# A change to a kernel

A Trainium2 kernel in Tile. Each change is traced through the code before it is run; then its result is given, and at the end why.

## The inputs

From the reference program:

~~~python
D_MODEL = 1024
BATCH = 1
SEQ = 1024
DEPTH = 1
HEAD_DIM = 64
D_MIX = D_MODEL
GDN_HEADS = (D_MIX // 2) // HEAD_DIM
GDN_WIDTH = GDN_HEADS * HEAD_DIM
SWA_Q_HEADS = (D_MIX - GDN_WIDTH) // HEAD_DIM
SWA_KV_HEADS = 2
SWA_GROUP = SWA_Q_HEADS // SWA_KV_HEADS
SWA_WIDTH = SWA_Q_HEADS * HEAD_DIM
SWA_KV_WIDTH = SWA_KV_HEADS * HEAD_DIM
WINDOW = 128
CONV_WIDTH = 4
CHUNK = 64
D_FF = ((8 * D_MODEL // 3 + 255) // 256) * 256
PROJ_WIDTH = 4 * GDN_WIDTH + 2 * GDN_HEADS + SWA_WIDTH + 2 * SWA_KV_WIDTH
EPS = 1e-6
kernel_name = 'hymba_gdn_swa_adaln'
_drawn_inputs = setup_inputs
def setup_inputs(seed: int = 0) -> dict:
    key = jax.random.key(seed)
    ks = jax.random.split(key, 20)
    f32 = jnp.float32
    nrm = lambda k, shape, scale: jax.random.normal(k, shape, f32) * scale
    gain = lambda k, shape: 1.0 + 0.1 * jax.random.normal(k, shape, f32)
    a_init = jax.random.uniform(ks[6], (DEPTH, GDN_HEADS), f32, 1.0, 16.0)
    dt = jnp.exp(jax.random.uniform(ks[7], (DEPTH, GDN_HEADS), f32, np.log(1e-3), np.log(1e-1)))
    return {
        'x': nrm(ks[0], (BATCH, SEQ, D_MODEL), 1.0),
        'c': nrm(ks[1], (BATCH, D_MODEL), 1.0),
        'w_ada': nrm(ks[2], (DEPTH, D_MODEL, 6 * D_MODEL), D_MODEL ** -0.5),
        'b_ada': nrm(ks[3], (DEPTH, 6 * D_MODEL), 0.1),
        'norm1_w': gain(ks[4], (DEPTH, D_MODEL)),
        'w_in': nrm(ks[5], (DEPTH, D_MODEL, PROJ_WIDTH), D_MODEL ** -0.5),
        'conv_w': nrm(ks[8], (DEPTH, CONV_WIDTH, 1, 3 * GDN_WIDTH), CONV_WIDTH ** -0.5),
        'a_log': jnp.log(a_init),
        'dt_bias': dt + jnp.log(-jnp.expm1(-dt)),
        'gdn_norm_w': gain(ks[9], (DEPTH, HEAD_DIM)),
        'q_norm_w': gain(ks[10], (DEPTH, HEAD_DIM)),
        'k_norm_w': gain(ks[11], (DEPTH, HEAD_DIM)),
        'sinks': nrm(ks[12], (DEPTH, SWA_Q_HEADS), 1.0),
        'w_out': nrm(ks[13], (DEPTH, D_MIX, D_MODEL), D_MIX ** -0.5),
        'norm2_w': gain(ks[14], (DEPTH, D_MODEL)),
        'w_gate': nrm(ks[15], (DEPTH, D_MODEL, D_FF), D_MODEL ** -0.5),
        'w_up': nrm(ks[16], (DEPTH, D_MODEL, D_FF), D_MODEL ** -0.5),
        'w_down': nrm(ks[17], (DEPTH, D_FF, D_MODEL), D_FF ** -0.5),
    }
def setup_inputs(seed=0):
    import zlib
    import numpy as np
    out = dict(_drawn_inputs(seed))
    spreads = {}
    factors = {'q_norm_w': 5.361, 'k_norm_w': 5.981, 'sinks': 26.984}
    for name, (base, spread) in spreads.items():
        noise = np.random.default_rng([zlib.crc32(name.encode()), seed]).standard_normal(out[name].shape)
        drawn = base * np.exp(spread * noise) if base else spread * noise
        out[name] = __import__('jax').numpy.asarray(drawn.astype(out[name].dtype))
    for name, factor in factors.items():
        out[name] = (out[name] * factor).astype(out[name].dtype)
    return out
~~~

## The kernel

This version passes the check below. Parts that the changes do not touch are left out, as marked.

~~~python
from contextlib import ExitStack
import concourse.bass as bass
import concourse.tile as tile
from concourse import mybir
from concourse.masks import make_identity
from concourse._compat import with_exitstack
F32 = mybir.dt.float32
F32R = mybir.dt.float32r
BF16 = mybir.dt.bfloat16
I32 = mybir.dt.int32
AF = mybir.ActivationFunctionType
ALU = mybir.AluOpType
AX = mybir.AxisListType
PSUM = bass.MemoryType.PSUM
P = 128
T = 1024
TH = 512
D = 1024
KT = D // P
H = 8
HD = 64
NB = T // P
FF = 2816
FF_CHUNKS = (6, 6, 6, 4)
ADA_TAGS = "bcd" * 5 + "bcde" * 4 + "d"
ADA_ITER = 14
ADA_DVE = ()
VISITS_A = (6, 4, 4, 4, 8, 12, 8, 4, 4, 6, 2, 10, 8, 2, 4, 2, 8, 10)
VISITS_B = (2, 4, 8, 7, 15, 16, 2, 14, 4)
WARM = (36, 16, 24, 8, 0)
# ... lines 31 to 45 left out
NEG = -1.0e30
# ... lines 47 to 49 left out
def tile_hybrid_layer(
# ... lines 51 to 55 left out
    ada: bass.AP,
# ... lines 57 to 63 left out
):
    nc = tc.nc
    pe, dve, act, pool, sp = nc.tensor, nc.vector, nc.scalar, nc.gpsimd, nc.sync
    cp = ctx.enter_context(tc.tile_pool(name="cp", bufs=1))
    px = ctx.enter_context(tc.tile_pool(name="px", bufs=6))
    stacks = {"left": [], "right": []}
    def open_pool(name, bufs, side="left"):
        stacks[side].append(tc.alloc_tile_pool(name=name, bufs=bufs, side=side, reuse_waits="tile"))
        return stacks[side][-1]
    def close_pools(n, side="left"):
        for _ in range(n):
            stacks[side].pop().release()
# ... lines 76 to 80 left out
    P_BUFS = {"u": 2, "sw": 2, "q0": 1, "q1": 1, "qq": 2}
    def t4(name, shape=(P, T), tag=None, dt=F32):
        if tag is None:
            return px.tile(list(shape), dt, tag="s4", name=name)
        return (px if tag == "e" else p4).tile(list(shape), dt, tag="s4" + tag, name=name, bufs=2)
    def t2(name):
        return cp.tile([P, TH], F32, tag="scr", name=name, bufs=3)
    def bank(tag, name):
        return psp.tile([P, TH], F32, tag=tag, name=name, bufs=P_BUFS[tag])
    cnt = {"warm": 0, "sm": 0, "dense": 0, "all": 0}
    def sm(name, q=None):
        if q is None:
            q = cnt["sm"] % 4
            cnt["sm"] += 1
        return bank(("q0", "q1", "qq", "qq")[q], name)
# ... lines 96 to 101 left out
    def bc(ap, shape):
        return ap.broadcast_to(list(shape))
    def half(hf):
        return slice(hf * TH, hf * TH + TH)
    ctx.enter_context(tc.manual_schedule(engines={mybir.EngineType.PE}))
    ident = cp.tile([P, P], F32, name="ident")
    make_identity(nc, ident)
    ones1 = cp.tile([P, 1], F32, name="ones1")
    pool.memset(ones1, 1.0)
    onesbd = cp.tile([P, P], F32, name="onesbd")
# ... lines 112 to 114 left out
    tribd = cp.tile([P, P], F32, name="tribd")
    pool.affine_select(out=tribd, in_=onesbd, compare_op=ALU.is_ge, fill=0.0, base=0,
                       pattern=[[1, P]], channel_multiplier=-1)
    cmask = cp.tile([P, HD], F32, name="cmask")
    pool.memset(cmask, 0.0)
    for lo in (0, 64):
        pool.affine_select(out=cmask[lo:lo + 64], in_=cmask[lo:lo + 64], compare_op=ALU.is_ge,
                           fill=NEG, base=0, pattern=[[1, HD]], channel_multiplier=-1)
    xt, done = {}, {}
    def load_x(hf):
        for k in range(KT):
            if k % 2 == 0:
                xt[k // 2, hf] = t4(f"xt{k}_{hf}", (P, 2, TH), tag="abad"[2 * hf + k // 4])
            done["x"] = sp.dma_start(out=xt[k // 2, hf][:, k % 2], in_=xT[k, :, half(hf)])
    def xs(k, hf):
        return xt[k // 2, hf][:, k % 2]
    sml = cp.tile([P, SMALL], F32, name="sml")
    sp.dma_start(out=sml, in_=small)
    load_x(0)
    rv = cp.tile([P, 24], F32, name="rv")
    sp.dma_start(out=rv, in_=rowvec.partition_broadcast(P))
    o = 0
    b_ada = sml[:, o:o + 48]; o += 48
    n1w = sml[:, o:o + 8]; o += 8
# ... lines 139 to 143 left out
    c_col = sml[:, o:o + 8]; o += 8
# ... lines 145 to 147 left out
    def rsqrt(out, x, n, name):
        tmp = cp.tile([P, 3, 32], F32, tag="rsq", name=f"rsq_{name}", bufs=2)
# ... lines 150 to 159 left out
    def split(hi, lo, src, eng):
        act.activation(out=r(hi), in_=src, func=AF.Copy)
        last = eng.tensor_tensor(out=r(lo), in0=src, in1=hi, op=ALU.subtract)
        if eng is pool:
            done["pool"] = last
    def wunit(src, name, kt=KT, eng=None, parts=None, raw=None, steps=1):
        if parts is None:
            w = wp.tile([P, 2, KT, P], F32, tag="w", name=name)
            parts = w[:, 0], w[:, 1]
        if raw is None:
            raw = wp.tile([P, KT, P], F32, tag="wr", name=name + "r")
        sp.dma_start(out=raw[:, 0:kt], in_=src)
        for i in range(steps):
            ks_ = slice(i * kt // steps, (i + 1) * kt // steps)
            split(parts[0][:, ks_], parts[1][:, ks_], raw[:, ks_], eng or pool)
# ... lines 175 to 179 left out
    def wpart(w, k):
        return w[0][:, k], w[1][:, k]
    def unit(ps, w, rhs, nk=KT):
        for k in range(nk):
            mm3(ps, wpart(w, k), rhs(k), k == 0, k == nk - 1)
            if k < nk - 1:
                yield
    def run(gen):
        for _ in gen:
            pass
    modc = cp.tile([P, 48], F32, name="modc")
    a1 = cp.tile([P, KT], F32, name="a1")
# ... lines 192 to 227 stand in the diff
        rs = cp.tile([P, 4], F32, tag="rs", name=f"rs_{name}", bufs=2)
        rstd_done[name] = rsqrt(rs, ms, 4, name)
        return rs
    def rstd_row(rs, name, q=None):
        pr = sm(f"rowps_{name}", q)
        for i in range(4):
            pe.transpose(out=pr[:, i * P:(i + 1) * P], in_=bc(rs[:, i:i + 1], (P, P)), identity=ident)
        row = t2(f"row_{name}")
        done["row"] = act.activation(out=row, in_=pr, func=AF.Copy)
        return row
    rows, rstd_done = {}, {}
    ht = [p16.tile([P, 2, 2, T], F32, tag="s16", name=f"h{k}") for k in range(4)]
    def h_hl(hf):
        return lambda k: (ht[k // 2][:, k % 2, 0, half(hf)], ht[k // 2][:, k % 2, 1, half(hf)])
    def keep_warm(n):
        ps = sm(f"warm{cnt['warm']}", 3)
        cnt["warm"] += 1
        for _ in range(n):
            pe.transpose(out=ps[:, 0:P], in_=ident, identity=ident)
    def norm1_gen(hf, q):
        sq = {}
        for k in range(KT):
            if k in (0, 2):
                pair = t4(f"sq{k}_{hf}", (P, 2, TH))
            sq[k] = pair[:, k % 2] if k < 4 else t2(f"sq{k}_{hf}")
            act.activation(out=sq[k], in_=xs(k, hf), func=AF.Square)
            if k % 4:
                eng = pool if k < 4 else dve
                eng.tensor_tensor(out=sq[k // 4 * 4], in0=sq[k // 4 * 4], in1=sq[k], op=ALU.add)
# ... lines 257 to 259 left out
        ps = sm(f"ssps{hf}", q)
# ... lines 261 to 266 left out
    def modulate(hi, lo, out, x, row, a, sh, eng):
        if eng is dve:
            done["dve"] = dve.scalar_tensor_tensor(out=out, in0=x, scalar=a, in1=row, op0=ALU.mult, op1=ALU.mult)
            act.activation(out=r(hi), in_=out, func=AF.Identity, bias=sh)
            done["lo"] = dve.scalar_tensor_tensor(out=r(lo), in0=out, scalar=sh, in1=hi, op0=ALU.add, op1=ALU.subtract)
        else:
            done["pool"] = eng.tensor_tensor(out=out, in0=x, in1=row, op=ALU.mult)
            act.activation(out=r(hi), in_=out, func=AF.Identity, scale=a, bias=sh)
            act.activation(out=out, in_=out, func=AF.Identity, scale=a, bias=sh)
            done["lo"] = dve.tensor_tensor(out=r(lo), in0=out, in1=hi, op=ALU.subtract)
    def modulate1(k, hf, row):
        hi, lo = h_hl(hf)(k)
        modulate(hi, lo, xs(k, hf), xs(k, hf), row, a1[:, k:k + 1], modc[:, k:k + 1], dve if (k % 2 == 0 if hf else k in (0, 1, 2, 7)) else pool)
    ktok, vs, abt = None, None, cp.tile([P, NB, 16], F32, name="abt")
    def skv_mm(ps, i, k):
        hi, lo = h_hl(i // 4)(k)
        tk = slice((i % 4) * P, (i % 4) * P + P)
        mm3(ps[:, 0:NSK], (hi[:, tk], lo[:, tk]), (wk_hi[:, k], wk_lo[:, k]), k == 0, k == KT - 1)
    def skv_out(ps, i):
        act.activation(out=abt[:, i], in_=ps[:, 256:272], func=AF.Copy)
        act.activation(out=ktok[:, i], in_=ps[:, 0:128], func=AF.Copy)
        act.activation(out=vs[:, i], in_=ps[:, 128:256], func=AF.Copy)
    tails = cp.tile([P, 12, 3], F32, name="tails")
    kns, kq, vts = {}, {}, {}
    def conv(ps, out, ct, hf):
        w = convw[:, ct * 4:ct * 4 + 4]
        act.activation(out=out, in_=ps, func=AF.Copy, scale=w[:, 3:4])
# ... lines 294 to 302 left out
    def key_evac(p, hf, ps):
        if hf == 0:
            kns[p] = t4(f"kn{p}")
        out = kns[p][:, half(hf)]
        conv(ps, out, 4 + p, hf)
        act.activation(out=out, in_=out, func=AF.Silu)
    def query_evac(p, hf, ps):
        if hf == 0:
            kq[p] = p8.tile([P, NB, 256], F32, tag="s8", name=f"kq{p}")
        qt = t2(f"qt{p}_{hf}")
        conv(ps, qt, p, hf)
        act.activation(out=kq[p][:, 4 * hf:4 * hf + 4, 64:192], in_=qt.rearrange("p (b c) -> p b c", b=4), func=AF.Silu)
    def value_evac(p, hf, ps):
        if hf == 0:
            vts[p] = t4(f"v{p}")
        out = vts[p][:, half(hf)]
        conv(ps, out, 8 + p, hf)
        act.activation(out=out, in_=out, func=AF.Silu)
    ZD = tc.dram_tile([4, P, T], F32, name="ZD")
    def gate_evac(p, hf, ps):
        z = t2(f"z{p}_{hf}")
        act.activation(out=z, in_=ps, func=AF.Silu)
        sp.dma_start(out=ZD[p, :, half(hf)], in_=z)
    qss = {}
    def wquery_evac(p, hf, ps):
        if hf == 0:
            qss[p] = t4(f"qs{p}", tag="c")
        act.activation(out=qss[p][:, half(hf)], in_=ps, func=AF.Copy)
    BASE = {"gk": 0, "gq": 4, "gv": 8, "gz": 12, "sq": 16}
    EVAC = {"gk": key_evac, "gq": query_evac, "gv": value_evac, "gz": gate_evac, "sq": wquery_evac}
    def two_units(kinds, tags):
        w = [wunit(wmain[BASE[kind] + p], f"w_{kind}{p}") for kind, p in kinds]
        for hf in range(2):
            for i, (kind, p) in enumerate(kinds):
                yield from proj(kind, p, (hf,), w[i], tags)
    def proj(kind, p, halves=(0, 1), w=None, tags=("u", "sw")):
        if w is None:
            w = wunit(wmain[BASE[kind] + p], f"w_{kind}{p}_{halves[0]}")
        for hf in halves:
            ps = dbank(f"ps_{kind}{p}_{hf}", tags)
            yield from unit(ps, w, h_hl(hf))
            EVAC[kind](p, hf, ps)
            yield
    ATAG = ("ee", "cc", "dd", "ee", "cc", "dd", "ee", "cc")
    START = (("gk", 0), ("gk", 1), ("gq", 0), ("gq", 1))
    queue = {}
    def o(eng, fn, **kw):
        with ExitStack() as es:
            if eng in queue:
                es.enter_context(tc.issue_after(queue[eng].ins))
            queue[eng] = getattr(eng, fn)(**kw)
        return queue[eng]
# ... lines 355 to 364 stand in the diff
    def halves(w):
        return (w[:, 0:4], w[:, 4:8])
    pre1 = cp.tile([P, KT], F32, name="pre1")
    o(dve, "scalar_tensor_tensor", out=pre1, in0=b_ada[:, 8:16], scalar=1.0, in1=n1w, op0=ALU.add, op1=ALU.mult)
    wg, w_raw = {}, {}
    for u in (0, 1):
        w = wp.tile([P, 2, KT, P], F32, tag="w", name=f"w_s{u}")
        wg[u] = w[:, 0], w[:, 1]
        w_raw[u] = wp.tile([P, KT, P], F32, tag="wr", name=f"w_s{u}r")
    w = p8.tile([P, 2, KT, P], F32, tag="s8", name="w_s2")
    wg[2] = w[:, 0], w[:, 1]
    wk_raw = p8.tile([P, KT, NSK], F32, tag="s8", name="wk_raw")
    wk_lo = p8.tile([P, KT, NSK], F32, tag="s8", name="wk_lo")
    wk_hi = p8.tile([P, KT, NSK], F32, tag="s8", name="wk_hi")
    load_pair(0)
    sp.dma_start(out=w_raw[0], in_=wmain[0])
    sp.dma_start(out=w_raw[1], in_=wmain[1])
    sqk = {}
    for k in range(KT):
        if k % 2 == 0:
# ... lines 385 to 393 stand in the diff
    w4 = [t4(f"w_s3{x}", (P, KT, P)) for x in "hl"]
    wg[3] = w4[0], w4[1]
    w_raw[3] = t4("w_s3r", (P, KT, P))
    wsrc = {2: wmain[4], 3: wmain[5]}
    def load_w(u):
        if u == 4:
            sp.dma_start(out=wk_raw, in_=wskv)
        elif u == 5:
            with tc.issue_after(done["ada"].ins):
                load_x(1)
        else:
            sp.dma_start(out=w_raw[u], in_=wsrc[u])
    for u in LOADS[0]:
        load_w(u)
    load_pair(1)
    keep_warm(WARM[0])
# ... lines 410 to 416 stand in the diff
    keep_warm(WARM[1])
    for a, b, c in zip(halves(wg[0][0]), halves(wg[0][1]), halves(w_raw[0])):
        start_split(a, b, c)
    with tc.issue_after(queue[act].ins):
        rows[0] = rstd_row(rs, "n1_0", 0)
    queue[act] = done["row"]
    start_split(wg[1][0], wg[1][1], w_raw[1])
# ... lines 424 to 429 stand in the diff
        else:
            for i in range(3):
                skv_mm(ps_s[i], i, k)
# ... lines 433 to 445 stand in the diff
        else:
            o(act, "activation", out=r(hi), in_=x, func=AF.Identity, scale=a, bias=sh)
            o(act, "activation", out=x, in_=x, func=AF.Identity, scale=a, bias=sh)
    def start_lo(k):
        hi, lo = h_hl(0)(k)
        x = xs(k, 0)
        if k in START_DVE:
            o(dve, "scalar_tensor_tensor", out=r(lo), in0=x, scalar=modc[:, k:k + 1], in1=hi, op0=ALU.add, op1=ALU.subtract)
        else:
            o(dve, "tensor_tensor", out=r(lo), in0=x, in1=hi, op=ALU.subtract)
    have = []
    for k in range(KT + 1):
        if k < KT:
            if k + 2 < KT:
# ... lines 460 to 465 stand in the diff
                    start_split(wg[step[1]][0], wg[step[1]][1], w_raw[step[1]])
                elif step[0] == "m":
                    o(pool, "tensor_tensor", out=xs(step[1], 0), in0=xs(step[1], 0), in1=rows[0], op=ALU.mult)
                else:
# ... lines 470 to 485 stand in the diff
                    start_mm(new, kk)
        if k == KT - 1:
            for u in LOADS[7]:
                load_w(u)
    next(n1)
    with tc.issue_after(done["x"].ins):
        w_2 = [wunit(wmain[2], "w_gk2", parts=[t4(f"w_gk2{x}", (P, KT, P), tag="e") for x in "hl"]), wunit(wmain[6], "w_gq2")]
    def skv_unit(i):
        ps = dbank(f"ps_skv{i}")
        for k in range(KT):
            skv_mm(ps, i, k)
            if k < KT - 1:
# ... lines 498 to 503 left out
    for _ in range(START_FILL):
        next(first)
    next(n1)
    for k in range(KT):
# ... lines 508 to 513 left out
    def chain(*gens):
        for g in gens:
            yield from g
    def tok(name):
        return cp.tile([P, H, NB], F32, name=name)
    beta, ed = tok("beta"), tok("ed")
    gst = cp.tile([P, 4, 64], F32, name="gst")
# ... lines 521 to 523 left out
    decbc = cp.tile([P, 4, 16], F32, name="decbc")
    def token_gen():
        tsc = t4("tsc", (P, 16, H, NB), tag="a")
# ... lines 527 to 529 left out
        dve.tensor_tensor(out=xa, in0=abt[:, :, 0:8].rearrange("p b h -> p h b"),
                          in1=bc(dtb_r.unsqueeze(2), (P, H, NB)), op=ALU.add)
        act.activation(out=eb, in_=abt[:, :, 8:16].rearrange("p b h -> p h b"), func=AF.Exp, scale=-1.0)
# ... lines 533 to 549 left out
        dve.scalar_tensor_tensor(out=gt, in0=lp, scalar=-1.0, in1=bc(ealog.unsqueeze(2), (P, H, NB)),
                                 op0=ALU.mult, op1=ALU.mult)
        yield
        psg = sm("psg")
# ... lines 554 to 563 left out
        pst = sm("pst")
        for i in range(2):
            pe.transpose(out=pst[:, i * P:(i + 1) * P], in_=gst[:, 2 * i:2 * i + 2].rearrange("p a c -> p (a c)"), identity=ident)
        act.activation(out=grow, in_=pst[:, 0:256].rearrange("p (a t) -> p a t", a=2), func=AF.Copy)
        drow = cp.tile([P, 2], F32, name="drow")
# ... lines 569 to 576 left out
    def load_row(q, p, name):
        row = t4(name, tag="e")
        for j in range(2):
            sp.dma_start(out=row[j * 64:j * 64 + 64], in_=Rv[q, 2 * p + j].partition_broadcast(64))
        return row
# ... lines 582 to 585 left out
    rnq = cp.tile([P, 4, 2, NB], F32, name="rnq")
    def tok_sumsq(src, out, name, q=(None, None), copy=None):
        for g in range(2):
            ps = sm(f"pst_{name}{g}", q[g])
            for i in range(4):
                pe.transpose(out=ps[:, i * P:(i + 1) * P], in_=src(4 * g + i), identity=ident)
            sq = t2(f"sq_{name}{g}")
# ... lines 593 to 595 left out
            if copy is not None:
                act.activation(out=copy[:, half(g)], in_=ps, func=AF.Copy)
    def scale_rows(x, src, name, q=(None, None)):
        wide = t4(f"wide_{name}", (P, NB, 2, HD), tag="d")
        srcb = bc(src.rearrange("p j b -> p b j").unsqueeze(3), (P, NB, 2, HD))
        for g in range(2):
            act.activation(out=wide[:, 4 * g:4 * g + 4], in_=srcb[:, 4 * g:4 * g + 4], func=AF.Copy)
        for g in range(2):
            ps = sm(f"psr_{name}{g}", q[g])
            for i in range(4):
                pe.transpose(out=ps[:, i * P:(i + 1) * P], in_=wide[:, 4 * g + i].rearrange("p j d -> p (j d)"),
                             identity=ident)
            dve.tensor_tensor(out=x[:, half(g)], in0=x[:, half(g)], in1=ps, op=ALU.mult)
    gtok = gst[:, 2].rearrange("p (h b) -> p h b", h=H)
    ees = {}
    def pair_stats(p):
        kn = kns[p]
        ee = ees[p] = t4(f"ee{p}", (P, 2, NB, HD), tag="a")
# ... lines 614 to 617 left out
        pool.tensor_tensor(out=ee, in0=ee, in1=bc(gtok[:, 2 * p:2 * p + 2].unsqueeze(3), (P, 2, NB, HD)), op=ALU.subtract)
        eef = ee.rearrange("p j b c -> p (j b) c")
        dve.tensor_tensor(out=eef, in0=eef, in1=bc(cmask.unsqueeze(1), (P, 16, HD)), op=ALU.min)
        act.activation(out=ee, in_=ee, func=AF.Exp)
        st = cp.tile([P, 4, NB], F32, tag="st", name=f"st{p}", bufs=2)
        kd = t4(f"kd{p}", (P, NB, 2, HD), tag="b")
# ... lines 624 to 626 left out
        rn = cp.tile([P, 4, NB], F32, tag="rn", name=f"rn{p}", bufs=2)
# ... lines 628 to 630 left out
        fk = cp.tile([P, 2, NB], F32, tag="fk", name=f"fk{p}", bufs=2)
        dve.tensor_tensor(out=fk, in0=rn[:, 0:2], in1=ed[:, 2 * p:2 * p + 2], op=ALU.mult)
        pool.tensor_tensor(out=kd, in0=kd, in1=bc(fk.rearrange("p j b -> p b j").unsqueeze(3), (P, NB, 2, HD)), op=ALU.mult)
# ... lines 634 to 642 left out
    def pair_products(p):
        kn, kb, ee = kns.pop(p), kq.pop(p), ees.pop(p)
        for g in range(2):
            aq = t4(f"aq{p}{g}", (P, 2, 4, 2, HD), tag="c")
            for j in range(2):
                ps = sm(f"psA{p}{g}{j}")
# ... lines 649 to 656 left out
                dve.tensor_tensor(out=aq[:, j], in0=pv,
                                  in1=bc(ee[:, j, 4 * g:4 * g + 4].unsqueeze(2), (P, 4, 2, HD)), op=ALU.mult)
# ... lines 659 to 663 left out
        pool.tensor_tensor(out=kb8, in0=kb8, in1=bc(eg8, (P, 16, 2, HD)), op=ALU.mult)
# ... lines 665 to 674 left out
    def solve():
        lanes = [t4(f"lanes{g}", (P, 32, 32), tag="e") for g in range(2)]
# ... lines 677 to 680 left out
        tmp = t2("soltmp")
        for i in range(1, 31):
            n = i * (31 - i)
            tv = [tmp[:, g * 256:g * 256 + n].rearrange("p (k r) -> p k r", k=i) for g in range(2)]
            for g, L in enumerate(lanes):
                dve.tensor_tensor(out=tv[g], in0=bc(L[:, i, i + 1:32].unsqueeze(1), (P, i, 31 - i)),
                                  in1=bc(L[:, 0:i, i:i + 1], (P, i, 31 - i)), op=ALU.mult)
            for g, L in enumerate(lanes):
# ... lines 689 to 691 left out
        xn_ = t4("xnat", (P, 32, 32), tag="a")
# ... lines 693 to 696 left out
    def value_gen(p):
        vt = vts.pop(p)
        bv = t4(f"bv{p}", (P, NB, 2, HD), tag="b")
        for g in range(2):
            pt = sm(f"pt_v{p}{g}")
            for i in range(4):
                b = 4 * g + i
                pe.transpose(out=pt[:, i * P:(i + 1) * P], in_=vt[:, b * P:(b + 1) * P], identity=ident)
            dve.tensor_tensor(out=bv[:, 4 * g:4 * g + 4], in0=pt.rearrange("p (b j d) -> p b j d", b=4, j=2),
                              in1=bc(beta[:, 2 * p:2 * p + 2, 4 * g:4 * g + 4].rearrange("p j b -> p b j").unsqueeze(3),
# ... lines 707 to 709 left out
    wqk = cp.tile([P, 1], F32, name="wqk")
    dve.tensor_scalar(out=wqk, in0=qnw, scalar1=knw, scalar2=8.0, op0=ALU.mult, op1=ALU.mult)
    ks = []
    def key_gen():
        sqk = t4("sqk", (P, 16, HD), tag="c")
        kt3 = ktok.rearrange("p b (v d) -> p (b v) d", v=2)
        act.activation(out=sqk, in_=kt3, func=AF.Square)
        ssk = cp.tile([P, 16], F32, name="ssk")
        dve.tensor_reduce(out=ssk, in_=sqk, axis=AX.X, op=ALU.add)
        dve.tensor_scalar(out=ssk, in0=ssk, scalar1=HD * EPS, scalar2=None, op0=ALU.add)
        rnk = cp.tile([P, 16], F32, name="rnk")
        rsqrt(rnk, ssk, 16, "sk")
        rnk3 = rnk.rearrange("p (b v) -> p b v", v=2)
        for v in range(2):
            ks.append(p8.tile([P, 2, T], F32, tag="s8", name=f"ks{v}"))
            kdp = t4(f"kdp{v}", (P, NB, 2, HD), tag="c")
            for dup in range(2):
                pool.tensor_tensor(out=kdp[:, :, dup], in0=ktok[:, :, v * HD:(v + 1) * HD],
                                   in1=bc(rnk3[:, :, v:v + 1], (P, NB, HD)), op=ALU.mult)
            yield
            for g in range(2):
                ps = sm(f"ps_kd{v}{g}")
                for i in range(4):
                    b = 4 * g + i
                    pe.transpose(out=ps[:, i * P:(i + 1) * P],
                                 in_=kdp[:, b].rearrange("p u d -> p (u d)"), identity=ident)
                act.activation(out=r(ks[v][:, 0, half(g)]), in_=ps, func=AF.Copy, scale=wqk)
                dve.scalar_tensor_tensor(out=r(ks[v][:, 1, half(g)]), in0=ps, scalar=wqk, in1=ks[v][:, 0, half(g)],
                                         op0=ALU.mult, op1=ALU.subtract)
        yield
    PAIRS = [pair_gen(p) for p in range(4)]
    token, keys = token_gen(), key_gen()
    dense = chain(first, *(proj(kind, 2, (hf,), w_2[i]) for hf in range(2) for i, kind in enumerate(("gk", "gq"))), *(skv_unit(i) for i in range(4, NB)), proj("gk", 0, (1,)), proj("gq", 0, (1,)),
                  proj("gk", 1, (1,)), proj("gq", 1, (1,)), proj("gk", 3), proj("gq", 3),
                  *(proj("gv", p) for p in range(4)), *(proj("sq", p) for p in range(4)), proj("gz", 0, tags=("u",)), proj("gz", 1, tags=("u",)),
                  two_units((("gz", 2), ("gz", 3)), ("u",)))
    def fill(n):
        with tc.high_priority():
            for _ in range(n):
# ... lines 749 to 759 stand in the diff
        fill(n)
        with tc.high_priority():
            next(visit)
    with tc.high_priority():
        solve()
    QS = tc.dram_tile([2, 4, P, T], F32R, name="QS")
    def wquery_gen(p):
        q = qss.pop(p)
        st = cp.tile([P, 2, NB], F32, tag="stq", name=f"stq{p}", bufs=2)
        tok_sumsq(lambda b: q[:, b * P:(b + 1) * P], st, f"sq{p}", (2, 3))
        for j in range(2):
            dve.tensor_scalar(out=st[:, j], in0=st[:, j], scalar1=HD * EPS, scalar2=SLOPE(2 * p + j) ** 2,
                              op0=ALU.add, op1=ALU.mult)
        rn = cp.tile([P, 2, NB], F32, tag="rnq_", name=f"rnq{p}", bufs=2)
# ... lines 774 to 776 left out
        qh, ql = (t4(f"q{x}{p}", tag="d") for x in "hl")
        act.activation(out=r(qh), in_=q, func=AF.Copy)
# ... lines 779 to 782 left out
    SLOPE = lambda hh: 2.0 ** -(hh + 1)
    base = cp.tile([P, 256], F32, name="base")
    basei = t2("basei")[:, 0:256].bitcast(I32)
    pool.iota(basei, pattern=[[1, 256]], base=-P, channel_multiplier=-1)
    pool.tensor_copy(out=base, in_=basei)
    pool.affine_select(out=base, in_=base, compare_op=ALU.is_ge, fill=NEG, base=P, pattern=[[-1, 256]], channel_multiplier=1)
    pool.affine_select(out=base, in_=base, compare_op=ALU.is_gt, fill=NEG, base=0, pattern=[[1, 256]], channel_multiplier=-1)
    slopes = cp.tile([P, H], F32, name="slopes")
    for g in range(2):
        for n in range(4):
            pool.memset(slopes[:, 4 * g + n:4 * g + n + 1], SLOPE(4 * g + 2 * (n % 2) + n // 2))
    queries = [wquery_gen(p) for p in range(4)]
    q0, q1, q2, q3 = queries
    values = [value_gen(p) for p in range(4)]
    v0, v1, v2, v3 = values
    for n, visit in zip(VISITS_B, (v0, v1, v2, v3, q0, q0, q1, q1, q2)):
# ... lines 799 to 806 stand in the diff
        if (grp, hf) not in mixed:
            mixed[grp, hf] = p16.tile([P, 4, 2, TH], F32, tag="s16", name=f"mix{grp}_{hf}")
        return mixed[grp, hf]
    def put_mixed(grp, b, src, eng, blks=slice(0, 4)):
        m = mixed_tile(grp, b // 4)
        bs = slice((b % 4) * P, (b % 4) * P + P)
        split(m[:, blks, 0, bs], m[:, blks, 1, bs], src, eng)
    S = [cp.tile([P, 4, P], F32, name=f"S{i}") for i in range(2)]
    for s_ in S:
        pool.memset(s_, 0.0)
    XTv = XT.rearrange("(q h b) g r c -> q b g r h c", q=2, h=H)
    XNv = XN.rearrange("(q h b) r c -> q b r h c", q=2, h=H)
    rvt = t4("rvt", (P, 2, 512))
    txs = []
    for i in range(2):
        tx = t4(f"tx{i}", (P, H, P), tag="b")
        txs.append(tx)
        for par in range(2):
            pool.memset(tx[par * 64 + 32:par * 64 + 64, :, 0:32], 0.0)
    def merge(b):
        aqb = t4(f"aqb{b}", (P, H, 2, HD), tag="a")
# ... lines 828 to 835 left out
        ps = sm(f"psm{b}", 2)
        for par in range(2):
            r0 = par * 64
            r1 = r0 + 32
            for h in range(H):
                pe.matmul(ps[r1:r1 + 32, h * 32:h * 32 + 32], lhsT=aqb[r0:r0 + 32, h, par, 32:64],
                          rhs=tx[r0:r0 + 32, h, 64:96], start=True, stop=True, tile_position=(r0, r1))
        for par in range(2):
            r1 = par * 64 + 32
            act.activation(out=tx[r1:r1 + 32, :, 96:128], in_=ps[r1:r1 + 32, 0:256].rearrange("p (h c) -> p h c", h=H),
                           func=AF.Copy)
        yield
        ps = sm(f"psn{b}", 2)
        for par in range(2):
            r0 = par * 64
            r1 = r0 + 32
            for h in range(H):
                pe.matmul(ps[r0:r0 + 32, h * 32:h * 32 + 32], lhsT=tx[r1:r1 + 32, h, 96:128],
                          rhs=tx[r1:r1 + 32, h, 32:64], start=True, stop=True, tile_position=(r1, r0))
        for par in range(2):
            r0 = par * 64
            act.activation(out=tx[r0:r0 + 32, :, 32:64], in_=ps[r0:r0 + 32, 0:256].rearrange("p (h c) -> p h c", h=H),
                           func=AF.Copy)
# ... lines 859 to 861 left out
    def scan_chunk(c):
        b, par = c // 2, c % 2
        if par == 0:
# ... lines 865 to 869 left out
            zon = t4(f"zon{b}", (P, 2, 4, P), tag="e")
            blk[b] = kvq, kqb, zon, sm(f"po{b}", 0)
# ... lines 872 to 877 left out
        pk = sm(f"pk{c}", 1)
# ... lines 879 to 881 left out
        act.activation(out=on[os_], in_=pk[os_], func=AF.Copy)
        yield
        pt = sm(f"ptr{c}", 1)
# ... lines 885 to 887 left out
        act.activation(out=rvt[rs, 1], in_=pt[rs], func=AF.Copy)
        yield
        if c < 15:
            pd = sm(f"pd{c}", 1)
# ... lines 892 to 896 left out
            for j in range(2):
                js = slice(j * 64, j * 64 + 64)
                pool.tensor_tensor(out=s1[js, :, js], in0=s0[js, :, js],
                                   in1=bc(decbc[js, :, c:c + 1], (64, 4, HD)), op=ALU.mult)
# ... lines 901 to 906 left out
    def scan_out(b):
        zon, po = blk.pop(b)[2:4]
        z, on = zon[:, 0], zon[:, 1].rearrange("p a t -> p (a t)")
        dve.tensor_tensor(out=on, in0=on, in1=po, op=ALU.add)
        sq = t2(f"sqo{b}")
        act.activation(out=sq, in_=on, func=AF.Square)
        so = cp.tile([P, H], F32, tag="so", name=f"so{b}", bufs=2)
        dve.tensor_reduce(out=so, in_=sq.rearrange("p (h d) -> p h d", h=H), axis=AX.X, op=ALU.add)
        rq = rnq[:, :, :, b].rearrange("p a j -> p (a j)")
        t1 = cp.tile([P, H], F32, tag="t1", name=f"t1_{b}", bufs=2)
# ... lines 917 to 919 left out
        fo = cp.tile([P, H], F32, tag="fo", name=f"fo{b}", bufs=2)
# ... lines 921 to 923 left out
        pool.tensor_tensor(out=on3, in0=on3, in1=bc(fo.unsqueeze(2), (P, H, HD)), op=ALU.mult)
# ... lines 925 to 927 left out
        pt = sm(f"pot{b}", 2)
        for p in range(4):
            pe.transpose(out=pt[:, p * P:(p + 1) * P], in_=on[:, p * P:(p + 1) * P], identity=ident)
# ... lines 931 to 937 left out
    def swa_a(b, g):
        nk = P if b == 0 else 2 * P
        k0 = 0 if b == 0 else (b - 1) * P
        if g == 0:
            qb = qbt[b] = t4(f"qb{b}", (P, H, P), dt=F32R)
# ... lines 943 to 946 left out
        s = sT[b, g] = t4(f"s{b}{g}", (P, 4, 256), tag=None if (2 * b + g) % 3 == 2 else "c")
        st = cp.tile([P, 6, 4], F32, tag="sst", name=f"sst{b}{g}", bufs=3)
        mx, m, e, nm, den, rec = (st[:, i] for i in range(6))
        for j in range(2):
# ... lines 951 to 957 left out
            for i in range(2):
                n = 2 * j + i
                dve.tensor_tensor_reduce(out=s[:, n, 0:nk], in0=ps[:, i, 0:nk], in1=base[:, 256 - nk:256],
                                         scale=1.0, scalar=NEG, op0=ALU.add, op1=ALU.max, accum_out=mx[:, n:n + 1])
        yield (s, st, nk)
    def swa_e(b, g, s, st, nk):
# ... lines 964 to 970 left out
        for n in range(4):
            act.activation(out=s[:, n, 0:nk], in_=s[:, n, 0:nk], func=AF.Exp, bias=nm[:, n:n + 1],
                           scale=SLOPE(4 * g + 2 * (n % 2) + n // 2), accum_out=den[:, n:n + 1])
# ... lines 974 to 976 left out
        pool.tensor_tensor(out=s[:, 0:2, 0:nk], in0=s[:, 0:2, 0:nk], in1=bc(rec[:, 0:2].unsqueeze(2), (P, 2, nk)), op=ALU.mult)
        for n in (2, 3):
            act.activation(out=s[:, n, 0:nk], in_=s[:, n, 0:nk], func=AF.Copy, scale=rec[:, n:n + 1])
    pTs = {}
    def swa_t(b, g):
        s = sT.pop((b, g))
        pT = pTs[b, g] = t4(f"pT{b}{g}", (P, 2, 4, P), tag="d")
        for x in range(1 if b == 0 else 2):
            pp = sm(f"psT{b}{g}{x}", 2).rearrange("p (n q) -> p n q", n=4)
            for n in range(4):
                pe.transpose(out=pp[:, n], in_=s[:, n, x * P:(x + 1) * P], identity=ident)
            with tc.high_priority():
                if x == 0:
                    act.activation(out=pT[:, x], in_=pp, func=AF.Copy)
# ... lines 991 to 993 left out
    def swa_o(b, g):
        nx = 1 if b == 0 else 2
        blk0 = 0 if b == 0 else b - 1
        pT = pTs.pop((b, g))
        ps = sm(f"psO{b}{g}", 2)
# ... lines 999 to 1006 left out
    def swa_gen():
        seq = [(b, g) for b in range(NB) for g in range(2)]
        for i in range(len(seq) + 3):
            st = None
            if i < len(seq):
                for st in swa_a(*seq[i]):
                    if st is None:
# ... lines 1014 to 1016 left out
            if st is not None:
# ... lines 1018 to 1023 left out
    h2 = [None] * KT
    def x1(dt, hf):
        return x1p[dt // 2, hf][:, dt % 2]
    def out_proj(hf):
        for dt in range(KT):
# ... lines 1029 to 1031 left out
            if dt % 2 == 0:
                x1p[dt // 2, hf] = t4(f"x1_{hf}{dt}", (P, 2, TH), tag="e" if hf and dt >= 4 else None)
            x = x1(dt, hf)
            sp.dma_start(out=x, in_=xT[dt, :, half(hf)])
            dve.scalar_tensor_tensor(out=x, in0=ps, scalar=modc[:, 16 + dt:17 + dt], in1=x, op0=ALU.mult, op1=ALU.add)
            if dt == 0:
                ssum2[hf] = cp.tile([P, TH], F32, tag="ssum2", name=f"ssum2_{hf}")
                act.activation(out=ssum2[hf], in_=x, func=AF.Square)
            else:
                sq = t2(f"sqx{hf}{dt}")
# ... lines 1042 to 1047 left out
    def norm2_gen(hf):
        ps = sm(f"ssps2{hf}", 2)
# ... lines 1050 to 1055 left out
    def modulated(out, k, hf, eng):
        x, row, a, sh = x1(k, hf), rows[2 + hf], a2[:, k:k + 1], modc[:, 24 + k:25 + k]
        if eng is dve:
            dve.scalar_tensor_tensor(out=out, in0=x, scalar=a, in1=row, op0=ALU.mult, op1=ALU.mult)
            act.activation(out=out, in_=out, func=AF.Identity, bias=sh)
        else:
            pool.tensor_tensor(out=out, in0=x, in1=row, op=ALU.mult)
            act.activation(out=out, in_=out, func=AF.Identity, scale=a, bias=sh)
    def first_half():
        for i, k in enumerate((0, 1, 2, 3, 4, 5, 6, 7)):
# ... lines 1066 to 1096 left out
    for n, visit in PRELUDE:
        fill(n)
        next({"m": first, "q2": q2, "q3": q3}[visit])
    for c in range(2 * NB):
# ... lines 1101 to 1108 left out
        for hook in range(3):
# ... lines 1110 to 1112 left out
            if at < GATE_HOOKS:
                fill(GATE_FILL)
            if at in Q3_HOOKS:
                next(q3)
            pace("swa", swa, SWA_PIECES * (at - SWA_FROM) // SWA_HOOKS)
            pace("out", out0, 2 * (at - OUT_FROM))
            if b + 1 < NB and (c % 2 == 0 and hook == 2 or c % 2 == 1 and hook == 1):
                next(mgen)
            if b and (c % 2 == 0 and hook == 2 or c % 2 == 1 and hook == 0):
                next(ogen)
    run(hooks)
    ogen = scan_out(NB - 1)
    next(ogen)
    next(ogen)
    for _ in range(12):
        next(out0, None)
    next(ogen)
# ... lines 1130 to 1135 left out
    for _ in range(7):
        next(out1)
    next(n2)
    for _ in range(11):
        next(out1)
    next(n2)
# ... lines 1142 to 1144 left out
    ALL = ("u", "sw", "q0", "q1", "u", "sw", "qq", "qq")
# ... lines 1146 to 1152 left out
    def mm_block(ps, lhs, rhs, n, first=True):
# ... lines 1154 to 1159 left out
    def weights1(p, a):
        w = wp.tile([P, 2, KT, P], F32, tag="w", name=f"w{a}_{p}")
        raw = wp.tile([P, KT, P], F32, tag="wr", name=f"w{a}_{p}r")
# ... lines 1163 to 1168 left out
    def down_sums(d, k0, k1):
        t = rpre.tile([P, NP, P], F32, tag="r", name=f"sd{d}_{k0}")[:, 0:8].rearrange("p (a k) n -> p a k n", a=4)
# ... lines 1171 to 1180 left out
    for p in range(NP):
        w = [weights1(p, a) for a in range(2)]
        ps = {}
        for a in range(2):
            for j in range(2):
                if a == 0:
                    ps[j] = fbank(f"ps_c{j}_{p}")
                mm_block(ps[j], lambda i: (w[a][:, 0, 4 * j + i], w[a][:, 1, 4 * j + i]), lambda i: B1[4 * a + i], 4, a == 0)
                if a == 0:
                    x = t2(f"X{j}_{p}")
                    done["X"] = act.activation(out=x, in_=ps[j], func=AF.Copy)
                    sp.dma_start(out=XD[p, j], in_=x)
                if (p, a, j) in ((0, 0, 0), (1, 0, 1)):
                    next(n2, None)
        av = t2(f"av{p}")
# ... lines 1196 to 1198 left out
        with tc.issue_after(done["X"].ins):
            down_sums(*sums.pop(0))
            if 2 <= p < 6:
                next(second)
# ... lines 1203 to 1205 left out
    def weights2(p):
        src, out = {}, {}
        for j in range(2):
            wa, wb, ws = (px.tile([P, 2, 4, P], F32, tag="s4", name=f"w{x}{j}_{p}") for x in "abs")
# ... lines 1210 to 1217 left out
        for j, n in ORDER:
            w = wg2.tile([P, 2, 4, P], F32, tag="w", name=f"w{n}{j}_{p}")
# ... lines 1220 to 1225 left out
    for p in range(NP):
        ops = ev.tile([P, 6, TH], F32, tag="ops", name=f"ops{p}")
        b21, b22, t1_, t2_, t3_, t4_ = (ops[:, i] for i in range(6))
        b12 = t2(f"b12d_{p}")
# ... lines 1230 to 1232 left out
        for j in range(2):
            xu[j] = t4(f"xu{j}_{p}", (P, 2, TH), tag="e")
            sp.dma_start(out=xu[j][:, 0], in_=XD[p, j])
        for j, n in ORDER:
            if n == "S1" and sums:
                with tc.issue_after(done["U"].ins):
                    down_sums(*sums.pop(0))
# ... lines 1240 to 1243 left out
            if first:
                bk[j, n] = fbank(f"ps_{n}{j}_{p}")
# ... lines 1246 to 1255 left out
        b11 = t2(f"b11_{p}")
# ... lines 1257 to 1265 left out
    def load_x1(i, hf):
        x1r[i, hf] = t4(f"x1r{i}_{hf}", (P, 2, TH))
        sp.dma_start(out=x1r[i, hf], in_=X1[i, hf])
    xr = lambda dt, hf: x1r[dt // 2, hf][:, dt % 2]
    def slices(n, i0, t, raw):
# ... lines 1271 to 1273 left out
        for i in range(m):
            split(t[:, i, 0], t[:, i, 1], raw[:, i], dve)
            out.append((t[:, i, 0], t[:, i, 1]))
        return out
    sets = [0]
    def right(n):
        out, k = [], sets[0]
        sets[0] += 1
        tiles = []
        for i in range(3 if k % 2 == 0 else 1):
            t = p16.tile([P, 4, 2, TH], F32, tag="s16", name=f"t{k}_{i}")
            tiles += [t[:, a:a + 1] for a in range(4)]
        if k % 2:
            for i in range(7):
                t = (sr if i < 4 else sl).tile([P, 1, 2, TH], F32, tag="t", name=f"t{k}_{i + 4}")
                tiles.append(t)
        for i in range(NP):
            if k == 0:
                if i % 2 == 0:
                    x = t4(f"t{k}_{i}r", (P, 2, TH))
                raw = x[:, i % 2:i % 2 + 1]
            else:
                raw = (rpre if i % 5 < 2 else sl).tile([P, 1, TH], F32, tag="tr", name=f"t{k}_{i}r")
            out += slices(n, i, tiles[i], raw)
        return out
    def left(src, name):
# ... lines 1300 to 1302 left out
        for k0 in range(0, NP, 4):
            n = min(4, NP - k0)
            w = wg2.tile([P, 2, 4, P], F32, tag="w", name=f"w{name}_{k0}")
# ... lines 1306 to 1313 left out
    u4 = [t4(f"U{d}", (P, 2, TH), tag="e") for d in range(2)]
    U = [u4[d // 2][:, d % 2] for d in range(4)]
    g2 = lambda dt: modc[:, 40 + dt:41 + dt]
# ... lines 1317 to 1319 left out
    def out_y(dt, hf):
        sp.dma_start(out=yT[dt, :, half(hf)], in_=xr(dt, hf))
# ... lines 1322 to 1332 left out
    last("P1", 0, lambda d: wdown[d][:, 0], 1, True, lambda d, ps: act.activation(out=U[d], in_=ps, func=AF.Copy))
# ... lines 1334 to 1364 left out
def kernel(**inputs):
# ... lines 1366 to 1371 left out
    def cols(v, n):
        return v.reshape(n, P).T
    def tiles(w):
        k, n = w.shape
        return w.reshape(k // P, P, n // P, P).transpose(2, 1, 0, 3)
    w_in = f["w_in"][0]
    w_ada = f["w_ada"][0]
    conv = f["conv_w"][0, :, 0].T.reshape(12, P, 4).transpose(1, 0, 2).reshape(P, 48)
    two = lambda v: _np.concatenate([v, v]).reshape(P, 1)
    parts = {
        "xT": f["x"][0].T.reshape(KT, P, T),
        "small": _np.concatenate(
# ... lines 1384 to 1390 stand in the diff
        "wgate": tiles(f["w_gate"][0]),
        "wup": tiles(f["w_up"][0]),
        "wdown": tiles(f["w_down"][0]).reshape(2, 4, P, FF // P // 2, 2, P).transpose(1, 2, 0, 4, 3, 5).reshape(4, P, 4, FF // P // 2, P),
    }
    nc = _bacc.Bacc("TRN2", target_bir_lowering=False, num_devices=1)
    arrays, args = {}, []
    for name, a in parts.items():
        a = _np.ascontiguousarray(a)
        arrays[f"in_{name}_dram"] = a
        args.append(nc.dram_tensor(f"in_{name}_dram", a.shape, _mybir.dt.from_np(a.dtype), kind="ExternalInput").ap())
    args.append(nc.dram_tensor("out_0_dram", (KT, P, T), _mybir.dt.float32, kind="ExternalOutput").ap())
# ... lines 1402 to 1404 left out
    y = res.results[0]["out_0_dram"].reshape(D, T)
    return _np.ascontiguousarray(y.T).reshape(1, T, D)
~~~

## The check

Each version is built for the chip and then run in the instruction-level simulator with its race detector on. The run must end, and the outputs must be finite and agree with the reference within bounds. A version can fail by a data race, a semaphore race, a deadlock, NaN or inf, wrong values, a read of memory that it has not written, or a refusal by the build. The simulator fills memory that was never written with NaN and refuses most reads of bytes that still belong to an earlier tile. Tile gives a tile its slot at its first write; tiles of one tag take their slots in the order in which the code first writes them, while other ready work may be reordered; a deadlock over slots is found when the kernel is built.

## Change 1, to the kernel above

~~~diff
--- before.py
+++ after.py
@@ -192,36 +192,45 @@
     a2 = cp.tile([P, KT], F32, name="a2")
     adat = {}
     act.activation(out=c_col, in_=c_col, func=AF.Silu)
-    cb = t4("cb")
-    ps_c = [sm(f"ps_c{g}") for g in range(2)]
-    for i in range(KT):
-        pe.transpose(out=ps_c[i // 4][:, i % 4 * P:(i % 4 + 1) * P], in_=bc(c_col[:, i:i + 1], (P, P)), identity=ident)
-    def copy_cb():
-        for g in range(2):
-            act.activation(out=cb[:, half(g)], in_=ps_c[g], func=AF.Copy)
+    sel = cp.tile([P, 1], F32, name="sel")
+    pool.memset(sel, 0.0)
+    for g in range(4):
+        pool.memset(sel[32 * g:32 * g + 1], 1.0)
     def load_ada(u, tag=None):
-        adat[u] = t4(f"ada{u}", tag=tag)
+        adat[u] = t4(f"ada{u}", (P, KT, P), tag=tag)
         done["ada"] = sp.dma_start(out=adat[u], in_=ada[u])
-    def mod_col(u, eng=dve, bias=True):
-        w = adat.pop(u)
-        if eng is dve:
-            dve.tensor_tensor_reduce(out=w, in0=w, in1=cb, scale=1.0, scalar=0.0, op0=ALU.mult, op1=ALU.add,
-                                     accum_out=modc[:, u:u + 1])
-        else:
-            eng.tensor_tensor(out=w, in0=w, in1=cb, op=ALU.mult)
-            act.activation(out=w, in_=w, func=AF.Copy, accum_out=modc[:, u:u + 1])
-        if bias:
-            dve.tensor_tensor(out=modc[:, u:u + 1], in0=modc[:, u:u + 1], in1=b_ada[:, u:u + 1], op=ALU.add)
+    def ada_rows(out, us):
+        for n, u in enumerate(us):
+            w = adat.pop(u)
+            for k in range(KT):
+                g = k % 4
+                pe.matmul(out[32 * g:32 * g + 32, n * P:(n + 1) * P], lhsT=bc(c_col[:, k:k + 1], (P, 32)), rhs=w[:, k],
+                          start=k < 4, stop=k >= 4, tile_position=(0, 32 * g))
+    def ada_cols(out, row, n):
+        for i in range(n):
+            pe.matmul(out[:, i:i + 1], lhsT=row[:, i * P:(i + 1) * P], rhs=sel, start=True, stop=True)
     ada_next = [16]
-    def ada_some(n, tag, eng=dve):
+    ada_open = []
+    def ada_load(n, tag):
         for u in range(ada_next[0], ada_next[0] + n):
             if "kd" in done:
                 with tc.issue_after(done["kd"].ins):
                     load_ada(u, tag)
             else:
                 load_ada(u, tag)
-            mod_col(u, eng)
+            ada_open.append(u)
         ada_next[0] += n
+    def ada_gen(us, q=None):
+        ps = sm(f"ps_ada{us[0]}", q)
+        ada_rows(ps, us)
+        yield
+        row, n = t2(f"ada_row{us[0]}"), len(us)
+        act.activation(out=row[:, 0:n * P], in_=ps[:, 0:n * P], func=AF.Copy)
+        yield
+        ada_cols(ps, row, n)
+        u = us[0]
+        dve.tensor_tensor(out=modc[:, u:u + n], in0=ps[:, 0:n], in1=b_ada[:, u:u + n], op=ALU.add)
+        yield
     def rstd(ps, name):
         ms = cp.tile([P, 4], F32, tag="ms", name=f"ms_{name}", bufs=2)
         dve.tensor_scalar(out=ms, in0=ps[:, 0:4], scalar1=1.0 / D, scalar2=EPS, op0=ALU.mult, op1=ALU.add)
@@ -355,10 +364,15 @@
     def load_pair(k):
         for u, tag in zip((k, k + 8), ATAG[k]):
             load_ada(u, tag)
-    def start_col(u):
-        w = adat.pop(u)
-        o(dve, "tensor_tensor_reduce", out=w, in0=w, in1=cb, scale=1.0, scalar=0.0, op0=ALU.mult, op1=ALU.add,
-          accum_out=modc[:, u:u + 1])
+    adarow = {}
+    def start_rows(k):
+        ada_rows(ps_a[:, k % 2 * 256:], (k, k + 8))
+    def start_cols(k):
+        if not k:
+            adarow[0] = t2("ada_row0")
+        row = adarow[0][:, k % 2 * 256:k % 2 * 256 + 256]
+        o(act, "activation", out=row, in_=ps_a[:, k % 2 * 256:k % 2 * 256 + 256], func=AF.Copy)
+        ada_cols(ps_a[:, k % 2 * 256:], row, 2)
     def start_split(hi, lo, src):
         o(act, "activation", out=r(hi), in_=src, func=AF.Copy)
         done["pool"] = o(pool, "tensor_tensor", out=r(lo), in0=src, in1=hi, op=ALU.subtract)
@@ -385,9 +399,6 @@
             pair = t4(f"sq{k}_0", (P, 2, TH))
         sqk[k] = pair[:, k % 2]
         o(act, "activation", out=sqk[k], in_=xs(k, 0), func=AF.Square)
-        if k == 5:
-            for g in range(2):
-                o(act, "activation", out=cb[:, half(g)], in_=ps_c[g], func=AF.Copy)
         if k:
             o(dve, "tensor_tensor", out=sqk[0], in0=sqk[0], in1=sqk[k], op=ALU.add)
     w_raw[2] = t4("w_s2r", (P, KT, P))
@@ -410,7 +421,6 @@
     ps = sm("ssps0", 0)
     for i in range(4):
         pe.matmul(ps[:, i:i + 1], lhsT=sqk[0][:, i * P:(i + 1) * P], rhs=ones1, start=True, stop=True)
-    start_col(0)
     with tc.issue_after(queue[dve].ins):
         rs = rstd(ps, "n1_0")
     queue[dve] = rstd_done["n1_0"]
@@ -424,6 +434,7 @@
     keep_warm(WARM[2])
     ps_u = [bank(t, f"ps_{kind}{p}_0") for t, (kind, p) in zip(("u", "sw", "u", "sw"), START)]
     ps_s = [sm(f"ps_skv{i}", i) for i in range(3)]
+    ps_a = sm("ps_ada", 3)
     def start_mm(u, k):
         if u < 4:
             mm3(ps_u[u], wpart(wg[u], k), h_hl(0)(k), k == 0, k == KT - 1)
@@ -433,13 +444,10 @@
     def start_in(k):
         a, sh, x = a1[:, k:k + 1], modc[:, k:k + 1], xs(k, 0)
         hi = h_hl(0)(k)[0]
-        if k:
-            start_col(k)
-            start_lo(k - 1)
-        start_col(8 + k)
-        o(dve, "scalar_tensor_tensor", out=a, in0=modc[:, 8 + k:9 + k], scalar=n1w[:, k:k + 1],
+        pa = ps_a[:, k % 2 * 256:]
+        o(dve, "scalar_tensor_tensor", out=a, in0=pa[:, 1:2], scalar=n1w[:, k:k + 1],
           in1=pre1[:, k:k + 1], op0=ALU.mult, op1=ALU.add)
-        o(dve, "tensor_tensor", out=sh, in0=sh, in1=b_ada[:, k:k + 1], op=ALU.add)
+        o(dve, "tensor_tensor", out=sh, in0=pa[:, 0:1], in1=b_ada[:, k:k + 1], op=ALU.add)
         if k in START_DVE:
             o(dve, "scalar_tensor_tensor", out=x, in0=x, scalar=a, in1=rows[0], op0=ALU.mult, op1=ALU.mult)
             o(act, "activation", out=r(hi), in_=x, func=AF.Identity, bias=sh)
@@ -460,6 +468,13 @@
                 for u in LOADS[k + 1]:
                     load_w(u)
                 load_pair(k + 2)
+            start_rows(k)
+        if k:
+            start_lo(k - 1)
+            for u in have:
+                start_mm(u, k - 1)
+        if k < KT:
+            start_cols(k)
             start_in(k)
             for step in POOL_AT[k]:
                 if step[0] == "w":
@@ -470,16 +485,11 @@
                     ks_ = slice(2 * step[1], 2 * step[1] + 2)
                     start_split(wk_hi[:, ks_], wk_lo[:, ks_], wk_raw[:, ks_])
         else:
-            start_lo(k - 1)
             n1 = norm1_gen(1, 3)
             next(n1)
             ktok = t4("ktok", (P, NB, P))
             vs = t4("vs", (P, NB, P))
         if k:
-            for u in have:
-                start_mm(u, k - 1)
-            if k <= 2:
-                keep_warm(WARM[2 + k])
             for new in [u for u in range(5) if JOIN[u] == k - 1]:
                 have.append(new)
                 for kk in range(k):
@@ -749,11 +759,21 @@
                 next(dense, None)
     def val(p):
         run(value_gen(p))
+    gens = []
     for i in range(ADA_ITER):
         fill(VISITS_A[0])
         with tc.issue_after(h_done[0].ins), tc.issue_after(h_done[1].ins):
-            ada_some(1, ADA_TAGS[2 * i], pool if i not in ADA_DVE else dve)
-            ada_some(1, ADA_TAGS[2 * i + 1])
+            ada_load(1, ADA_TAGS[2 * i])
+            ada_load(1, ADA_TAGS[2 * i + 1])
+        if i % 2:
+            for g in gens:
+                next(g, None)
+            gens = [g for g in (gens + [ada_gen(ada_open[-4:])])][-3:]
+            next(gens[-1])
+    for _ in range(2):
+        fill(2)
+        for g in gens:
+            next(g, None)
     next(token)
     p0, p1, p2, p3 = PAIRS
     for n, visit in zip(VISITS_A[1:], (token, token, p2, p0, p2, p0, p2, p1, p0, keys, p1, p3, keys, p1, keys, p3, p3)):
@@ -799,8 +819,10 @@
         fill(n)
         next(visit)
         if visit is v3:
-            for i in range(32 - 2 * ADA_ITER):
-                ada_some(1, "b", pool if i % 4 else dve)
+            ada_load(32 - 2 * ADA_ITER, "b")
+            gens = ada_gen(ada_open[-4:], 2)
+        if visit in (q0, q1):
+            next(gens, None)
     dve.scalar_tensor_tensor(out=a2, in0=modc[:, 32:40], scalar=1.0, in1=n2w, op0=ALU.add, op1=ALU.mult)
     mixed = {}
     def mixed_tile(grp, hf):
@@ -1384,7 +1406,7 @@
             [cols(f["b_ada"][0], 48), cols(f["norm1_w"][0], 8), cols(f["norm2_w"][0], 8), conv,
              two(f["gdn_norm_w"][0]), two(f["q_norm_w"][0]), two(f["k_norm_w"][0]), cols(f["c"][0], 8)], axis=1),
         "rowvec": _np.concatenate([f["a_log"][0], f["dt_bias"][0], f["sinks"][0]]),
-        "ada": w_ada.T.reshape(48, P, D),
+        "ada": tiles(w_ada),
         "wmain": tiles(_np.concatenate([w_in[:, 512:1024], w_in[:, 0:512], w_in[:, 1024:2048], w_in[:, 2064:2576]], axis=1)),
         "wskv": _np.concatenate([w_in[:, 2576:2832], w_in[:, 2048:2064]], axis=1).reshape(KT, P, NSK).transpose(1, 0, 2),
         "wout": tiles(f["w_out"][0]),
~~~

### Trace

1. Hunks in order.
 - Setup: `cb` (tag s4), `ps_c` and `mod_col` go. `sel` [128,1], `ada_rows`, `ada_cols`, `ada_load` and `ada_gen` come. `adat` tiles become [P,KT,P], still 4 KiB per partition.
 - Start helpers: `start_rows`, `start_cols`, one `scr` tile `ada_row0`.
 - The two `cb` copies and `start_col(0)` are removed.
 - `ps_a = sm("ps_ada", 3)`: a `qq` bank.
 - `start_in` reads `ps_a` instead of `modc`.
 - Loop: rows(k), lo(k-1), mm(k-1), cols(k), in(k); two `keep_warm` calls go.
 - ADA loop: loads in twos, a generator per four units. After `v3`: four loads of tag `b`, one generator with q=2.
 - Host: `ada` becomes `tiles(w_ada)`.

2. Values. `tiles` on [1024,6144] gives [48,128,8,128], indexed [u, p, k, n] = w[128k+p, 128u+n]. `c_col[p,k]` is the Silu of c[128k+p]. `ada_rows` for g=1 runs k=1 (start) and k=5 (stop) and leaves 32 equal rows, on partitions 32..63, holding that partial dot product. All four quadrants are written, so the 128-partition copy reads only written words. `sel` is 1 at partitions 0, 32, 64 and 96, so `ada_cols` puts the sum of the four partials in column i, transposed to output partition n. The sum is complete and counted once.

3. Do the start flags destroy a partial sum? For n=0 the order is k=0..3 start in quadrants 0..3, then k=4..7 accumulate there. For n=1 the next starts clear bits of the same bank, but n=0 is finished by then. The Trainium skill's PSUM page states that `first_mm` clears bits, not data, over bank × written quadrants. In `start_rows` the second half of the bank is closed before the other half starts. `ada_cols` writes with start=True only after the copy of those rows, since it needs `row`. Sums survive.

4. Operand legality. `lhsT=bc(c_col[:, k:k+1], (P, 32))` has K=128, M=32, output start 32g and `tile_position=(0, 32 * g)`; the skill's TensorE page ties the column tile to the output's start partition, 0/32/64/96. The row tile is the same for all, and different column tiles may share a bank. A [P,1] rhs is already used with `ones1`. The DVE reads take one PSUM operand (`pa[:, 1:2]`) with SBUF partners. `sel` is SBUF on Pool; its memsets start at 0, 32, 64 and 96.

5. Start loop on `ps_a`. k=0: rows to columns 0..255, ACT copy to row half 0, cols to 0 and 1, DVE reads 1 and 0. k=1: rows to 256..511, same bank as the DVE reads of k=0; both are accesses of one tile, so they are ordered. k=2 rewrites 0..255 after the k=0 reads. k=7 uses the upper half. `row` half 0 is rewritten at k=2 after PE read it at k=0. No unordered pair results.

6. Who writes `modc` now? `sh` = `modc[:,k]` is written from `pa[:,0:1]` plus bias before use by `activation` and `start_lo`. `modc[:,8:16]` is no longer written; the printed readers use 0..7, 16.., 24.., 32:40 and 40... Previously those columns lacked their bias, so only `a` could use them; `a` now reads `pa[:,1:2]`. Closed.

7. PE order in the loop. At k=3: rows(3), then mm(2), both needing only earlier instructions; cols(3) needs the ACT copy of rows(3). Joined units cover `range(k)`, including k-1, because `have.append` follows the mm(k-1) pass. At k=8, lo(7) and mm(7) run, then `norm1_gen`. No duplicate or missed k.

8. Slots at the start. Pair k+2 takes the tag of pair k-1 (ATAG period 3), whose rows(k-1) precede it. `qq` has two slots: `ps_ada` and `ps_skv2`. The next q=3 tile belongs to `norm1_gen`, after the last read of `ps_a`. `scr`: row_n1_0 and ada_row0 leave one of three, and both end by k=7.

9. ADA loop count. i=1: g1 rows on 16..19. i=3: g1 copies, g2 rows. i=5: g1 cols, g2 copies, g3 rows. i=7: g1 is exhausted and dropped by `[-3:]`. i=13: g5 cols, g6 copies, g7 rows; the two trailing rounds finish g6, then g7. Units 16..43 are complete. Open banks are at most three consecutive in q0, q1, qq, qq, hence distinct; one `scr` row is held at a time. The dense work shown uses `dbank`; its tags `u`,`sw` appear in `proj`, with the helper left out.

10. Do loads now block PE, which issues in code order? A group has at most two of any tag: b c d b, c d b c, ..., c d e b. Tag `e` first appears at index 18 (i=9), and both `e` slots are held by `w_gk2`. Its last matmul must precede rows of that group. Ten fills of 6 give 60 steps; gk2 h0, gq2 h0 and gk2 h1 take 24, plus what remains of `first`. Its length is in left-out lines, but it would need over 36 steps to matter.

11. Four tiles of tag `b` with two slots: 44 and 45 land, 46 waits for the release of 44. Rows of 44 sit at the first `next(gens)` after `q0`, and depend on DMA 44 only; in PE order they precede rows of 46. Does SP block behind 46? Same-tag first writes keep code order; other ready DMAs can go ahead. So 44 is read, released, 46 follows. No cycle.

12. The last generator holds one `qq` bank from after `q0`'s first visit to after `q1`'s first. `tok_sumsq` with q=(2,3) then moves its tiles through the other slot, each read by its own evacuation, independent of later PE work. Nexts at q0, q0, q1, q1 give three stages and one exhausted call; `modc[:,44:48]` is written before the MLP part.

13. Weighing. No certain fault appears. Riskiest is the four-tile `b` load, closed by rows of 44 needing only DMA 44; then the `e` wait, resting on the step count. `cb`'s removal only frees an s4 slot. The forecast is a pass, with a slot deadlock as the leading alternative.

Verdict before the run: it passes the check (chance of passing: 77 in 100).

### Result

The version passed the check. It also gave the right result on a Trainium2 chip.

## Why change 1 passed

A near version read memory that it had not written, or went out of bounds:

~~~text
RuntimeError: Attempt to read data for sbuf tensor h0_125 (id: 21) accessed memory that's uninitialized
~~~

From that version to this one:

~~~diff
--- before.py
+++ after.py
@@ -455,6 +455,4 @@
             o(act, "activation", out=r(hi), in_=x, func=AF.Identity, scale=a, bias=sh)
             o(act, "activation", out=x, in_=x, func=AF.Identity, scale=a, bias=sh)
-        if k:
-            start_lo(k - 1)
     def start_lo(k):
         hi, lo = h_hl(0)(k)
@@ -473,4 +471,5 @@
             start_rows(k)
         if k:
+            start_lo(k - 1)
             for u in have:
                 start_mm(u, k - 1)
@@ -487,5 +486,4 @@
                     start_split(wk_hi[:, ks_], wk_lo[:, ks_], wk_raw[:, ks_])
         else:
-            start_lo(k - 1)
             n1 = norm1_gen(1, 3)
             next(n1)
~~~

The easiest break is at the top of the loop. `start_mm(u, k - 1)` feeds `mm3` both halves from `h_hl(0)`, and only `start_lo(k - 1)` writes the lo half. In this version `start_lo(k - 1)` stands directly under `if k:`, ahead of `for u in have:`. It therefore covers every k from 1 to KT, including the last trip.

In the near version `start_lo(k - 1)` closed `start_in(k)`, and for the last k it stood in the `else`. Both places come after the `start_mm` pass. Tile derives dependencies from the order in which the code makes its accesses, so a matmul coded before its operand's writer gets no wait on it. The message names `h0_125`, and `ht[0]`, named `h0`, holds k = 0 and 1. At k = 1 `have` is still empty, and units joining then run after `start_in`. The read is therefore likely `start_mm(u, 1)` at k = 2, with lo of k = 1 unwritten. The message names no instruction, and the `JOIN` values are not printed.

The rule comes from the code order and the message. The kernel before the change was protected because `start_in(k)`, or the `else` on the last trip, called `start_lo(k - 1)` and ran before the `start_mm` loop.

The trace in hindsight. Step 7 decided it, though thinly: "rows(3), then mm(2), both needing only earlier instructions" holds only because `start_lo(2)` stands above that matmul. The step names lo(7) but not who writes lo of k = 2.

The recount agrees: seven groups cover units 16 to 43, ten fills of 6 make 60, and three half projections take 24.

Step 10 rested on the left-out length of `first`, and step 11 on the scheduler moving other DMAs ahead. The successful build settles both for this schedule, since a slot deadlock would have stopped it.

To carry over. When a change moves matmuls ahead of a helper that used to write one of their operands, check, for the first trip with a consumer and for the last trip, that the operand's write stands earlier in code than the read. Tile adds no wait for a writer that comes later.
